# A change to a kernel

A Trainium2 kernel in Tile for eight cores. Each change is traced through the code before it is run; then its result is given, and at the end why.

## The inputs

From the reference program:

~~~python
D_MODEL = 1024
BATCH = 1
SEQ = 1024
DEPTH = 1
CHUNK = 64
WIDTH_A = D_MODEL // 2
HEAD_DIM_A = 128
N_HEADS_A = WIDTH_A // HEAD_DIM_A
CONV_K = 4
WIDTH_B = D_MODEL - WIDTH_A
HEAD_DIM_B = 64
N_HEADS_B = WIDTH_B // HEAD_DIM_B
IDX_HEADS = 8
IDX_DIM = 64
TOPK_KEYS_MAX = 256
Q_BLOCK = 128
REL_BUCKETS = 32
REL_MAX_DIST = 1024
N_EXPERTS = 32
TOP_K = 4
D_FF_EXPERT = 1024
SWIGLU_ALPHA = 1.702
SWIGLU_LIMIT = 7.0
MOE_BLOCK = 128
EPS = 1e-6
IN_SPLITS = (3 * WIDTH_A, WIDTH_A, N_HEADS_A, N_HEADS_A, 3 * WIDTH_B, IDX_HEADS * IDX_DIM, IDX_DIM, IDX_HEADS)
D_IN = 3 * WIDTH_A + WIDTH_A + 2 * N_HEADS_A + 3 * WIDTH_B + IDX_HEADS * IDX_DIM + IDX_DIM + IDX_HEADS
kernel_name = "hybrid_gdn_dsa_moe_block"
_drawn_inputs = setup_float32
def setup_float32(seed: int = 0) -> dict:
    key = jax.random.key(0)
    ks = jax.random.split(key, 24)
    f32 = jnp.float32
    nrm = lambda k, shape, s: jax.random.normal(k, shape, f32) * s
    D = D_MODEL
    return {
        'x': nrm(ks[0], (BATCH, SEQ, D), 1.0),
        'c': nrm(ks[1], (BATCH, D), 1.0),
        'rel_bias': nrm(ks[2], (REL_BUCKETS, N_HEADS_B), 0.5),
        'mod_w': nrm(ks[3], (DEPTH, D, 6 * D), 0.5 * D ** -0.5),
        'mod_b': nrm(ks[4], (DEPTH, 6 * D), 0.02),
        'norm_mix_w': 1.0 + nrm(ks[5], (DEPTH, D), 0.02),
        'norm_ffn_w': 1.0 + nrm(ks[6], (DEPTH, D), 0.02),
        'w_in': nrm(ks[7], (DEPTH, D, D_IN), D ** -0.5),
        'conv_w': nrm(ks[8], (DEPTH, CONV_K, 3 * WIDTH_A), 0.5),
        'a_log': jnp.log(jax.random.uniform(ks[9], (DEPTH, N_HEADS_A), f32, 1.0, 16.0)),
        'dt_bias': nrm(ks[10], (DEPTH, N_HEADS_A), 0.1),
        'gdn_norm_w': 1.0 + nrm(ks[11], (DEPTH, HEAD_DIM_A), 0.02),
        'q_norm_w': 1.0 + nrm(ks[12], (DEPTH, HEAD_DIM_B), 0.02),
        'k_norm_w': 1.0 + nrm(ks[13], (DEPTH, HEAD_DIM_B), 0.02),
        'w_out': nrm(ks[14], (DEPTH, D, D), D ** -0.5),
        'router_w': nrm(ks[15], (DEPTH, D, N_EXPERTS), D ** -0.5),
        'router_b': nrm(ks[16], (DEPTH, N_EXPERTS), 0.01),
        'w1': nrm(ks[17], (DEPTH, N_EXPERTS, D, 2 * D_FF_EXPERT), D ** -0.5),
        'b1': nrm(ks[18], (DEPTH, N_EXPERTS, 2 * D_FF_EXPERT), 0.02),
        'w2': nrm(ks[19], (DEPTH, N_EXPERTS, D_FF_EXPERT, D), D_FF_EXPERT ** -0.5),
        'b2': nrm(ks[20], (DEPTH, N_EXPERTS, D), 0.02),
    }
def setup_float32(seed=0):
    import zlib
    import numpy as np
    out = dict(_drawn_inputs(seed))
    spreads = {}
    factors = {'rel_bias': 3.423,
     'norm_mix_w': 5.654,
     'norm_ffn_w': 12.367,
     'a_log': 3.345,
     'dt_bias': 8.0,
     'gdn_norm_w': 8.0,
     'q_norm_w': 8.0,
     'k_norm_w': 8.0,
     'router_b': 27.218,
     'b1': 27.709,
     'b2': 64.0}
    for name, (base, spread) in spreads.items():
        noise = np.random.default_rng([zlib.crc32(name.encode()), seed]).standard_normal(out[name].shape)
        drawn = base * np.exp(spread * noise) if base else spread * noise
        out[name] = __import__('jax').numpy.asarray(drawn.astype(out[name].dtype))
    for name, factor in factors.items():
        out[name] = (out[name] * factor).astype(out[name].dtype)
    return out
def setup_inputs():
    return {k: jnp.asarray(v).astype(jnp.bfloat16) for k, v in setup_float32(0).items()}
~~~

## The kernel

This version passes the check below. Parts that the changes do not touch are left out, as marked.

~~~python
from contextlib import ExitStack
import ml_dtypes
import numpy as np
import concourse.bass as bass
from concourse import mybir
BF = mybir.dt.bfloat16
FH = mybir.dt.float16
F32 = mybir.dt.float32
I32 = mybir.dt.int32
U8 = mybir.dt.uint8
ALU = mybir.AluOpType
ACT = mybir.ActivationFunctionType
AX = mybir.AxisListType
RG = [list(range(8))]
EPS = 1e-6
NEG = -1e30
CAP = 256
NIT = 17
DBG = None
def input_shard_spec():
    ax = ("core_a", "core_b", "hbm")
    return {
        "mod_w": (None, None, ax),
        "mod_b": (None, ax),
        "w1": (None, ax, None, None),
        "b1": (None, ax, None),
        "w2": (None, ax, None, None),
        "b2": (None, ax, None),
    }
def _bucket(rel):
    n = np.abs(rel)
    b = np.minimum(n, 7)
    for i, t in enumerate([8, 15, 27, 50, 91, 166, 305, 559]):
        b = np.where(n >= t, 8 + i, b)
    return b + np.where(rel > 0, 16, 0)
def _tables():
    bf = ml_dtypes.bfloat16
    p = np.arange(128)
# ... lines 39 to 52 left out
        axis=1,
# ... lines 54 to 72 left out
def _dbg(nc, name, ap):
    if DBG is not None and name in DBG:
        d = nc.dram_tensor("dbg_" + name, list(ap.shape), ap.dtype)
        nc.sync.dma_start(out=d[tuple(slice(None) for _ in ap.shape)], in_=ap)
def kernel(tc, ins, outs):
    nc = tc.nc
    out = outs[0]
    with ExitStack() as top:
        _body(tc, nc, ins, out, top)
def _body(tc, nc, ins, out, top):
# ... lines 83 to 86 left out
    wp = top.enter_context(tc.sbuf_pool(name="wp", bufs=1))
    big = top.enter_context(tc.psum_pool(name="big", bufs=2))
    sm = top.enter_context(tc.psum_pool(name="sm", bufs=1))
    gp = top.enter_context(tc.psum_pool(name="gp", bufs=3))
    def slot(i, shape, name, dt=BF):
        return wp.tile(shape, dt, name=name, tag=f"s{i}")
    def psg(shape, dt=F32, name="pg"):
        return gp.tile(shape, dt, name=name, tag="g")
    def psb(shape, dt=F32, name="pbig"):
        return big.tile(shape, dt, name=name, tag="big", padded_shape=None)
    def pss(shape, dt=F32, name="psm"):
        return sm.tile(shape, dt, name=name, tag="sm")
    mm = nc.tensor.matmul
    cb = cst.tile([128, 1024], BF, name="cb")
    nc.sync.dma_start(out=cb[:], in_=tab["cb"][:, :])
    ident, before, ones, keep, iota = (
        cb[:, 0:128],
        cb[:, 128:256],
        cb[:, 256:384],
        cb[:, 384:512],
        cb[:, 512:768],
    )
    flip, c17 = cb[:, 768:896], cb[:, 896:1024]
    idh = cst.tile([128, 128], FH, name="idh")
    nc.vector.tensor_copy(out=idh[:], in_=ident)
    cf = cst.tile([128, 384], F32, name="cf")
    cm = cst.tile([128, 7, 128], FH, name="cm")
    val = cst.tile([128, 17 + NIT], F32, name="val")
    utri, sgt, onesf = cf[:, 0:128], cf[:, 128:256], cf[:, 256:384]
    NV = 45
    vca = cst.tile([14, 128], BF, name="vca")
    nc.scalar.dma_start(out=vca[0:8, :], in_=ins["c"][0].rearrange("(r p) -> r p", p=128))
    nc.scalar.dma_start(out=vca[8:14, :], in_=ins["mod_b"][0].rearrange("(r p) -> r p", p=128))
    vec = cst.tile([NV - 14, 128], BF, name="vec")
# ... lines 121 to 141 left out
    adt = cst.tile([128, 2, 4], BF, name="adt")
# ... lines 143 to 147 left out
    wg, wkv = wgk[:, :, 0:320], wgk[:, :, 320:448]
    nc.sync.dma_start(out=wkv[:, :, 0:64], in_=wi[:, :, bass.ds(pid * 64 + 2568, 64)])
    nc.sync.dma_start(out=wkv[:, :, 64:128], in_=wi[:, :, bass.ds(pid * 64 + 3080, 64)])
    wki = pm.tile([128, 8, 136], BF, name="wki")
# ... lines 152 to 155 left out
    wq = slot(7, [128, 8, 512], "wq")
    nc.sync.dma_start(out=wq[:], in_=wi[:, :, 2056:2568])
    wba = pm.tile([128, 8, 8], BF, name="wba")
# ... lines 159 to 162 left out
    wz = slot(6, [128, 8, 512], "wz")
# ... lines 164 to 167 left out
    adm = pm.tile([128, 1024], BF, name="adm")
    nc.sync.dma_start(out=adm[:], in_=tab["adm"][:, bass.ds(896 - pid * 128, 1024)])
    oh = pm.tile([32, 1152], BF, name="oh")
    nc.sync.dma_start(out=oh[:], in_=tab["oh"][:, bass.ds(896 - pid * 128, 1152)])
    rb = pm.tile([32, 8], BF, name="rb")
    nc.sync.dma_start(out=rb[:], in_=ins["rel_bias"][:, :])
    vt = cst.tile([128, NV], F32, name="vt")
# ... lines 175 to 180 left out
    ct = cst.tile([128, 8], FH, name="ct")
    ce = cst.tile([128, 8], F32, name="ce")
# ... lines 183 to 190 left out
    modc = cst.tile([128, 6], F32, name="modc")
    nc.vector.tensor_tensor(out=modc[:], in0=mp[:], in1=vt[:, 8:14], op=ALU.add)
    moda = cst.tile([128, 8, 6], F32, name="moda")
# ... lines 194 to 198 left out
    a1 = cst.tile([128, 8], F32, name="a1")
    nc.vector.scalar_tensor_tensor(out=a1[:], in0=mo[:, 8:16], scalar=1.0, in1=vt[:, 14:22], op0=ALU.add, op1=ALU.mult)
    rows = cst.tile([128, 4, 1024], FH, name="rows")
    rc = cst.tile([128, 32], FH, name="rc")
# ... lines 203 to 205 left out
    nc.vector.tensor_copy(out=rc[:, 24:32], in_=mo[:, 40:48])
    def make_rows():
        for j in range(8):
            rp = psg([128, 512])
            for q in range(4):
                b = j * 4 + q
                mm(rp[:, q * 128 : (q + 1) * 128], lhsT=rc[:, b : b + 1].to_broadcast([128, 128]), rhs=ident, start=True, stop=True)
            nc.vector.tensor_copy(out=rows[:, j // 2, (j % 2) * 512 : (j % 2) * 512 + 512], in_=rp[:])
    ssq = cst.tile([128, 8], F32, name="ssq")
    junk = pm.tile([128, 1024], FH, name="junk")
    jk2 = pm.tile([128, 1024], BF, name="jk2", tag="mk")
# ... lines 217 to 222 left out
    nsc = cst.tile([128, 4, 16], F32, name="nsc")
    def rstd_of(dst, src, scale, eps=EPS):
        n = dst.shape[1]
        x, h_, t = nsc[:, 0, 0:n], nsc[:, 1, 0:n], nsc[:, 2, 0:n]
        v = nc.vector
        v.tensor_scalar(out=x, in0=src, scalar1=scale, scalar2=eps, op0=ALU.mult, op1=ALU.add)
        v.tensor_scalar(out=t.bitcast(I32), in0=x.bitcast(I32), scalar1=1, scalar2=None, op0=ALU.arith_shift_right)
        v.tensor_scalar(out=dst.bitcast(I32), in0=t.bitcast(I32), scalar1=-1.0, scalar2=float(0x5F3759DF), op0=ALU.mult, op1=ALU.add)
        v.tensor_scalar(out=h_, in0=x, scalar1=-0.5, scalar2=None, op0=ALU.mult)
        for _ in range(3):
            v.tensor_tensor(out=t, in0=dst, in1=dst, op=ALU.mult)
            v.tensor_tensor(out=t, in0=t, in1=h_, op=ALU.mult)
            v.scalar_tensor_tensor(out=dst, in0=t, scalar=1.5, in1=dst, op0=ALU.add, op1=ALU.mult)
    rst = cst.tile([128, 8], F32, name="rst")
# ... lines 237 to 241 left out
    ht2 = [slot(10 + i, [128, 4, 1024], "ht", FH) for i in range(2)]
    def ht(k, sl=slice(None)):
        return ht2[k // 4][:, k % 4, sl]
    for k in range(8):
        tp = (pss if k % 4 == 3 else psg)([128, 1024], FH)
        for i in range(8):
            nc.tensor.transpose(tp[:, i * 128 : (i + 1) * 128], xh[i // 4][:, i % 4, k * 128 : (k + 1) * 128], idh[:])
        if k % 2 == 0:
            nc.vector.tensor_scalar(out=ht(k), in0=tp[:], scalar1=a1[:, k : k + 1], scalar2=mo[:, k : k + 1], op0=ALU.mult, op1=ALU.add)
        else:
            nc.scalar.activation(ht(k), tp[:], ACT.Identity, bias=mo[:, k : k + 1], scale=a1[:, k : k + 1])
    hto = pm.tile([128, 8, 128], FH, name="hto")
    for i in range(2):
        nc.vector.tensor_copy(out=hto[:, i * 4 : i * 4 + 4], in_=ht2[i][:, :, bass.ds(pid * 128, 128)])
    kip = psb([128, 1024])
    for n in range(2):
        for k in range(8):
            mm(kip[:, n * 512 : (n + 1) * 512], lhsT=wki[:, k, 0:128], rhs=ht(k, slice(n * 512, (n + 1) * 512)), start=k == 0, stop=k == 7)
    kit = pm.tile([128, 1024], FH, name="kit")
    nc.scalar.copy(out=kit[:], in_=kip[:])
    def own(w, lo, n):
        p = pss([128, n])
        for k in range(8):
            mm(p[:], lhsT=hto[:, k], rhs=w[:, k, lo : lo + n], start=k == 0, stop=k == 7)
        return p
    def heads_t(src, scale, name):
        tp = pss([64, 1024], FH)
        for h in range(8):
            nc.tensor.transpose(tp[:, h * 128 : (h + 1) * 128], src[:, h], idh[:])
        r = pm.tile([64, 8, 128], FH, name=name, tag={"qt": "ktm"}.get(name, name))
        rv = r[:].rearrange("p h q -> p (h q)")
        if scale is None:
            nc.scalar.copy(out=rv, in_=tp[:])
        else:
            nc.vector.tensor_scalar(out=rv, in0=tp[:], scalar1=scale, scalar2=0.125, op0=ALU.mult, op1=ALU.mult)
        return r
    qip = pss([128, 4, 128])
    for a in range(4):
        for k in range(8):
            mm(qip[:, a], lhsT=wxq[:, k, a * 128 : (a + 1) * 128], rhs=hto[:, k], start=k == 0, stop=k == 7)
    qit = pm.tile([128, 4, 128], FH, name="qit")
    nc.vector.tensor_copy(out=qit[:], in_=qip[:])
    wip = own(wki, 128, 8)
    wis = pm.tile([128, 8], F32, name="wis")
    nc.vector.tensor_scalar(out=wis[:], in0=wip[:], scalar1=512.0 ** -0.5, scalar2=None, op0=ALU.mult)
    wab = pm.tile([128, 2, 8], F32, name="wab")
    nc.scalar.activation(wab[:, 0], wis[:], ACT.Abs)
    nc.scalar.activation(wab[:, 1], wis[:], ACT.Sign)
    pw = mx.enter_context(tc.sbuf_pool(name="pw", bufs=2))
    rl2 = slot(8, [128, 2, 1024], "rl2", F32)
    sc = pm.tile([128, 1024], F32, name="sc", tag="D")
    for h in range(8):
        pq = slice(64 * (h % 2), 64 * (h % 2) + 64)
        dp = psb([128, 1024])
        for n in range(2):
            c = slice(n * 512, (n + 1) * 512)
            mm(dp[:, c], lhsT=qit[pq, h // 2], rhs=kit[pq, c], start=True, stop=True)
        rl = rl2[:, h % 2]
        nc.scalar.activation(rl, dp[:], ACT.Relu, scale=wab[:, 0, h : h + 1])
        if h == 0:
            nc.vector.tensor_scalar(out=sc[:], in0=rl, scalar1=wab[:, 1, 0:1], scalar2=None, op0=ALU.mult)
        else:
            nc.vector.scalar_tensor_tensor(out=sc[:], in0=rl, scalar=wab[:, 1, h : h + 1], in1=sc[:], op0=ALU.mult, op1=ALU.add)
    hi = pm.tile([128, 1], F32, name="hi")
    lo = pm.tile([128, 1], F32, name="lo")
    nc.vector.tensor_tensor_reduce(out=rl2[:, 0], in0=adm[:], in1=sc[:], scale=1.0, scalar=-3e38, op0=ALU.subtract, op1=ALU.max, accum_out=lo[:])
    nc.vector.tensor_tensor_reduce(out=sc[:], in0=sc[:], in1=adm[:], scale=1.0, scalar=-3e38, op0=ALU.add, op1=ALU.max, accum_out=hi[:])
    _dbg(nc, "sc", sc[:])
    half = pm.tile([128, NIT + 1], F32, name="half")
    rng = pm.tile([128, 1], F32, name="rng")
    nc.vector.tensor_scalar(out=rng[:], in0=hi[:], scalar1=lo[:, 0:1], scalar2=1.0 + 2.0**-10, op0=ALU.add, op1=ALU.mult)
    nc.vector.tensor_scalar(out=half[:], in0=val[:, 16 : 17 + NIT], scalar1=rng[:, 0:1], scalar2=None, op0=ALU.mult)
    nmid = pm.tile([128, NIT + 1], F32, name="nmid")
    nc.vector.scalar_tensor_tensor(out=nmid[:, 0:1], in0=hi[:], scalar=-1.0, in1=half[:, 0:1], op0=ALU.mult, op1=ALU.subtract)
    cnt = pm.tile([128, NIT], F32, name="cnt")
    st = pm.tile([128, NIT], F32, name="st")
    for j in range(NIT):
        nc.scalar.activation(junk[:], sc[:], ACT.Sign, bias=nmid[:, j : j + 1], accum_out=cnt[:, j : j + 1])
        nc.gpsimd.tensor_scalar(out=st[:, j : j + 1], in0=cnt[:, j : j + 1], scalar1=-512.0, scalar2=0.5, op0=ALU.is_ge, op1=ALU.subtract)
        nc.gpsimd.tensor_scalar(out=nmid[:, j + 1 : j + 2], in0=st[:, j : j + 1], scalar1=half[:, j : j + 1], scalar2=nmid[:, j : j + 1], op0=ALU.mult, op1=ALU.add)
    thr = pm.tile([128, 1], F32, name="thr")
    nc.vector.scalar_tensor_tensor(out=thr[:], in0=nmid[:, NIT : NIT + 1], scalar=-1.0, in1=half[:, NIT : NIT + 1], op0=ALU.mult, op1=ALU.add)
    mk = pm.tile([128, 1024], BF, name="mk", tag="mk")
    nc.vector.tensor_scalar(out=mk[:], in0=sc[:], scalar1=thr[:, 0:1], scalar2=NEG, op0=ALU.is_lt, op1=ALU.mult)
    _dbg(nc, "mk", mk[:])
    w1s, w2s = [None] * 4, [None] * 4
    def load_w(e, pool, pre, base):
        a = ins["w1"][0, e].rearrange("(k p) n -> p k n", p=128)
        b = ins["w2"][0, e].rearrange("(k p) n -> p k n", p=128)
        w1s[e], w2s[e] = [], []
        for i in range(4):
            t = pool.tile([128, 2, 2048], BF, name="w1", tag=f"{pre}{base + i}")
            for k in range(2):
                nc.sync.dma_start(out=t[:, k], in_=a[:, 2 * i + k])
            w1s[e].append(t)
        for i in range(2):
            t = pool.tile([128, 4, 1024], BF, name="w2", tag=f"{pre}{base + 4 + i}")
            for k in range(2):
                nc.sync.dma_start(out=t[:, 2 * k : 2 * k + 2], in_=b[:, 4 * i + 2 * k : 4 * i + 2 * k + 2])
            w2s[e].append(t)
    kvp = psb([128, 8, 128])
    for i in range(8):
        for k in range(8):
            mm(kvp[:, i], lhsT=ht(k, slice(i * 128, (i + 1) * 128)), rhs=wkv[:, k], start=k == 0, stop=k == 7)
    bap = pss([128, 8, 8])
    for i in range(8):
        for k in range(8):
            mm(bap[:, i], lhsT=ht(k, slice(i * 128, (i + 1) * 128)), rhs=wba[:, k], start=k == 0, stop=k == 7)
    ba = pm.tile([128, 8, 8], F32, name="ba")
    nc.vector.tensor_copy(out=ba[:], in_=bap[:])
    vsb = pm.tile([128, 8, 64], FH, name="vsb")
    nc.scalar.copy(out=vsb[:], in_=kvp[:, :, 64:128])
    ksq = pm.tile([128, 8, 64], F32, name="ksq", tag="qsq")
    nc.scalar.activation(ksq[:], kvp[:, :, 0:64], ACT.Square)
    krs = pm.tile([128, 8], F32, name="krs")
    nc.vector.reduce_sum(krs[:], ksq[:], axis=AX.X)
    rstd_of(krs[:], krs[:], 1.0 / 64)
    kn = pm.tile([128, 8, 64], FH, name="kn")
    nc.vector.tensor_tensor(out=kn[:], in0=kvp[:, :, 0:64], in1=krs[:].unsqueeze(2).to_broadcast([128, 8, 64]), op=ALU.mult)
    ktp = pss([64, 1024], FH)
    for i in range(8):
        nc.tensor.transpose(ktp[:, i * 128 : (i + 1) * 128], kn[:, i], idh[:])
    ktm = pm.tile([64, 1024], FH, name="ktm", tag="ktm")
    nc.vector.tensor_scalar(out=ktm[:], in0=ktp[:], scalar1=vt[0:64, 32:33], scalar2=None, op0=ALU.mult)
    kta = pm.tile([64, 8, 1024], FH, name="kta", tag="K")
    va = slot(0, [128, 8, 512], "va", FH)
    with tc.collective(replica_groups=RG, shared_outs=[kta[:], va[:]], sems=1) as cc:
        inc = cc.remote_dma_broadcast_einops(va[:], vsb[:].rearrange("p i d -> p (i d)"), remote_sem=cc.sems[0], repeat="R p f -> S p R f")
        inc += cc.remote_dma_broadcast_einops(kta[:], ktm[:], remote_sem=cc.sems[0], repeat="R p f -> S p R f")
        cc.wait_inc(cc.sems[0], inc, acquire=[kta[:], va[:]])
    _dbg(nc, "kta", kta[:])
    qp = own(wq, 0, 512)
    qpv = qp[:].rearrange("p (h d) -> p h d", h=8)
    qsq = pm.tile([128, 8, 64], F32, name="qsq", tag="qsq")
    nc.scalar.activation(qsq[:], qpv, ACT.Square)
    qrs = pm.tile([128, 8], F32, name="qrs")
    nc.vector.reduce_sum(qrs[:], qsq[:], axis=AX.X)
    rstd_of(qrs[:], qrs[:], 1.0 / 64)
    qn = pm.tile([128, 8, 64], FH, name="qn")
    nc.vector.tensor_tensor(out=qn[:], in0=qpv, in1=qrs[:].unsqueeze(2).to_broadcast([128, 8, 64]), op=ALU.mult)
    qt = heads_t(qn, vt[0:64, 31:32], "qt")
    strip = nc.dram_tensor("strip", [8, 1152], BF)
    ss = pm.tile([8, 1152], BF, name="ss")
    for n in range(0, 1152, 384):
        bp = pss([8, 384])
        mm(bp[:], lhsT=rb[:], rhs=oh[:, n : n + 384], start=True, stop=True)
        nc.scalar.copy(out=ss[:, n : n + 384], in_=bp[:])
    nc.sync.dma_start(out=strip[:, :], in_=ss[:])
    b4 = slot(7, [128, 4, 1024], "bias")
    sv = strip[:, :]
    def load_bias(h):
        nc.sync.dma_start(out=b4[:, h % 4], in_=bass.AP(sv.tensor, h * 1152, [[1, 128], [1, 1024]]))
    for h in range(4):
        load_bias(h)
    make_rows()
    ybuf = nc.dram_tensor("ybuf", [1152, 1024], FH)
    zt = pm.tile([128, 1024], FH, name="zt", tag="qsq")
    nc.gpsimd.memset(zt[:], 0.0)
    for i in range(9):
        nc.gpsimd.dma_start(out=ybuf[i * 128 : (i + 1) * 128, :], in_=zt[:])
    b1r = pm.tile([32, 256], BF, name="b1r")
    nc.gpsimd.dma_start(out=b1r[:], in_=ins["b1"][0].rearrange("e (j f) -> (e j) f", f=256))
    b1t = cst.tile([128, 2, 32], F32, name="b1t")
    bp = psg([128, 2, 32], BF)
    for j in range(2):
        nc.tensor.transpose(bp[:, j], b1r[:, bass.ds(j, 128, step=2)], ident[0:32, 0:32])
    nc.vector.tensor_copy(out=b1t[:, 0], in_=bp[:, 0])
    nc.vector.tensor_scalar(out=b1t[:, 1], in0=bp[:, 1], scalar1=1.0, scalar2=None, op0=ALU.add)
    wo = [slot(2 + i, [128, 4, 1024], "wo") for i in range(2)]
    for i in range(2):
        for k in range(2):
            nc.sync.dma_start(out=wo[i][:, 2 * k : 2 * k + 2], in_=ins["w_out"][0].rearrange("(k p) n -> p k n", p=128)[:, 4 * i + 2 * k : 4 * i + 2 * k + 2])
    xo = pm.tile([128, 1024], BF, name="xo")
    nc.sync.dma_start(out=xo[:], in_=ins["x"][0, bass.ds(pid * 128, 128), :])
    rw = pm.tile([128, 8, 32], BF, name="rw")
    nc.sync.dma_start(out=rw[:], in_=ins["router_w"][0].rearrange("(k p) n -> p k n", p=128))
    rbi = pm.tile([1, 32], BF, name="rbi")
    nc.sync.dma_start(out=rbi[:], in_=ins["router_b"][:, :])
    wof = [slot(4 + i, [128, 4, 1024], "wof", FH) for i in range(2)]
    for i in range(2):
        for k in range(4):
            nc.vector.tensor_tensor(out=wof[i][:, k], in0=wo[i][:, k], in1=rows[:, 0], op=ALU.mult)
    def bc(ap, n):
        return ap.unsqueeze(2).to_broadcast([128, 8, n])
    al = pm.tile([128, 2], F32, name="al")
    nc.vector.tensor_copy(out=al[:, 0:1], in_=adt[:, 0, bass.ds(hd, 1)])
    nc.vector.tensor_copy(out=al[:, 1:2], in_=adt[:, 1, bass.ds(hd, 1)])
    gb = pm.tile([128, 2, 8], F32, name="gb")
    nc.vector.tensor_copy(out=gb[:, 0], in_=ba[:, :, bass.ds(hd, 1)].rearrange("p i o -> p (i o)"))
    nc.vector.tensor_scalar(out=gb[:, 1], in0=ba[:, :, bass.ds(hd + 4, 1)].rearrange("p i o -> p (i o)"), scalar1=al[:, 1:2], scalar2=None, op0=ALU.add)
    beta = pm.tile([128, 8], F32, name="beta")
    nc.scalar.activation(beta[:], gb[:, 0], ACT.Exp, scale=-1.0)
    nc.vector.tensor_scalar(out=beta[:], in0=beta[:], scalar1=1.0, scalar2=None, op0=ALU.add)
    nc.vector.reciprocal(beta[:], beta[:])
    ea = pm.tile([128, 1], F32, name="ea")
    nc.scalar.activation(ea[:], al[:, 0:1], ACT.Exp)
    g = pm.tile([128, 8], F32, name="g")
    ab = pm.tile([128, 8], F32, name="ab")
# ... lines 440 to 444 left out
    nc.vector.tensor_scalar(out=g[:], in0=g[:], scalar1=ea[:, 0:1], scalar2=-1.0, op0=ALU.mult, op1=ALU.mult)
    _dbg(nc, "g", g[:])
    gcp = psg([128, 16])
    mm(gcp[:, 0:8], lhsT=utri, rhs=g[:], start=True, stop=True)
    mm(gcp[:, 8:16], lhsT=onesf, rhs=g[:], start=True, stop=True)
    gc = pm.tile([128, 16], F32, name="gc")
    nc.vector.tensor_copy(out=gc[:], in_=gcp[:])
    egc = pm.tile([128, 16], F32, name="egc")
    nc.scalar.activation(egc[:], gc[:], ACT.Exp)
    edl = pm.tile([128, 8], F32, name="edl")
    nc.vector.tensor_tensor(out=edl[:], in0=gc[:, 8:16], in1=gc[:, 0:8], op=ALU.subtract)
    nc.scalar.activation(edl[:], edl[:], ACT.Exp)
    gm = pm.tile([128, 8, 128], F32, name="gm", tag="gm")
    for n in range(8):
        nc.vector.tensor_scalar(out=gm[:, n], in0=utri, scalar1=g[:, n : n + 1], scalar2=None, op0=ALU.mult)
    et = pm.tile([128, 8, 128], FH, name="et")
    for n in range(2):
        s = slice(n * 4, n * 4 + 4)
        gdp = psg([128, 4, 128])
        mm(gdp[:], lhsT=sgt, rhs=gm[:, s], start=True, stop=False)
        mm(gdp[:], lhsT=ident, rhs=keep.unsqueeze(1).to_broadcast([128, 4, 128]), start=False, stop=True)
        nc.scalar.activation(et[:, s], gdp[:], ACT.Exp)
    _dbg(nc, "et", et[:])
    dg = pm.tile([128, 12, 128], BF, name="dg", tag="dg")
    for j in range(12):
        nc.vector.tensor_scalar(out=dg[:, j], in0=ident, scalar1=vt[:, 33 + j : 34 + j], scalar2=None, op0=ALU.mult)
    uu = []
    for t, (lo_, w) in enumerate([(0, 128), (128, 128), (256, 64)]):
        us = pm.tile([w, 1028], FH, name=f"us{t}", tag=f"us{t}")
        nc.gpsimd.memset(us[:, 0:4], 0.0)
        u = pm.tile([w, 8, 128], FH, name=f"u{t}", tag=f"u{t}")
        for n in range(2):
            up = psg([w, 512])
            for k in range(8):
                mm(up[:], lhsT=wg[:, k, lo_ : lo_ + w], rhs=ht(k, slice(n * 512, (n + 1) * 512)), start=k == 0, stop=k == 7)
            nc.scalar.copy(out=us[:, 4 + n * 512 : 516 + n * 512], in_=up[:])
        for n in range(2):
            cp = psg([w, 512])
            for j in range(4):
                mm(cp[:], lhsT=dg[0:w, t * 4 + j, 0:w], rhs=us[:, 1 + j + n * 512 : 1 + j + (n + 1) * 512], start=j == 0, stop=j == 3)
            nc.scalar.activation(u[:, n * 4 : n * 4 + 4].rearrange("p i q -> p (i q)"), cp[:], ACT.Silu)
        uu.append(u)
    qT, kT, vT = uu
    _dbg(nc, "kT", kT[:])
    zp = own(wz, 0, 512)
    zs = pm.tile([128, 512], FH, name="zs")
    nc.scalar.activation(zs[:], zp[:], ACT.Silu)
    sq = pm.tile([128, 2, 1024], BF, name="sq", tag="gm")
    nc.gpsimd.tensor_tensor(out=sq[:, 0], in0=qT[:].rearrange("p i q -> p (i q)"), in1=qT[:].rearrange("p i q -> p (i q)"), op=ALU.mult)
    nc.gpsimd.tensor_tensor(out=sq[:, 1], in0=kT[:].rearrange("p i q -> p (i q)"), in1=kT[:].rearrange("p i q -> p (i q)"), op=ALU.mult)
    nrp = psg([128, 16])
    for j in range(16):
        mm(nrp[:, j : j + 1], lhsT=sq[:, j // 8, (j % 8) * 128 : (j % 8 + 1) * 128], rhs=ones[:, 0:1], start=True, stop=True)
    nr = pm.tile([128, 16], F32, name="nr")
    nc.vector.tensor_copy(out=nr[:], in_=nrp[:])
    rstd_of(nr[:], nr[:], 1.0)
    rq, rk = nr[:, 0:8], nr[:, 8:16]
    fs = pm.tile([128, 3, 8], F32, name="fs")
    nc.vector.tensor_tensor(out=fs[:, 0], in0=rk, in1=beta[:], op=ALU.mult)
    nc.vector.tensor_tensor(out=fs[:, 1], in0=fs[:, 0], in1=egc[:, 0:8], op=ALU.mult)
    nc.vector.tensor_tensor(out=fs[:, 2], in0=rk, in1=edl[:], op=ALU.mult)
    kp = psg([128, 8, 128], FH)
    for i in range(8):
        nc.tensor.transpose(kp[:, i], kT[:, i], idh[:])
    g4 = slot(11, [128, 4, 8, 128], "g4", FH)
    k4 = [pm.tile([128, 8, 128], FH, name=f"k4{j}", tag=t) for j, t in enumerate(["us0", "us1"])] + [g4[:, 0], g4[:, 1]]
    nc.vector.tensor_tensor(out=k4[0][:], in0=kp[:], in1=bc(rk, 128), op=ALU.mult)
    for j in range(3):
        nc.vector.tensor_tensor(out=k4[1 + j] if j else k4[1][:], in0=kp[:], in1=bc(fs[:, j], 128), op=ALU.mult)
    vp2 = psg([128, 8, 64], FH)
    for i in range(8):
        nc.tensor.transpose(vp2[:, i], vT[:, i], idh[0:64, 0:64])
    bv = pm.tile([128, 8, 64], FH, name="bv")
    nc.vector.tensor_tensor(out=bv[:], in0=vp2[:], in1=bc(beta[:], 64), op=ALU.mult)
    kh = pm.tile([128, 2, 8, 128], FH, name="kh", tag="dg")
    for j in range(2):
        tp = psg([128, 8, 128], FH)
        for i in range(8):
            nc.tensor.transpose(tp[:, i], k4[j][:, i], idh[:])
        if j == 0:
            nc.scalar.copy(out=kh[:, j], in_=tp[:])
        else:
            nc.scalar.mul(out=kh[:, j], in_=tp[:], mul=-1.0)
    nl = g4[:, 2]
    at = pm.tile([128, 8, 128], FH, name="at", tag="u2")
    for src_, dst in ((kh[:, 1], nl), (qT, at[:])):
        for n in range(2):
            lp = psg([128, 4, 128])
            for i in range(4):
                mm(lp[:, i], lhsT=kh[:, 0, n * 4 + i], rhs=src_[:, n * 4 + i], start=True, stop=True)
            nc.vector.tensor_tensor(out=dst[:, n * 4 : n * 4 + 4], in0=lp[:], in1=et[:, n * 4 : n * 4 + 4], op=ALU.mult)
    pass
    T = pm.tile([128, 8, 128], FH, name="T", tag="us0")
    TT = pm.tile([128, 8, 128], FH, name="TT", tag="us1")
    nlm = slot(10, [128, 4, 8, 128], "nlm", FH)
    W = pm.tile([128, 8, 128], FH, name="W", tag="us2")
    idb = idh[:].unsqueeze(1).to_broadcast([128, 4, 128])
    for lv in range(7):
        nm_ = nlm[:, lv % 4]
        (nc.vector if lv < 2 else nc.gpsimd).tensor_tensor(out=nm_, in0=nl, in1=cm[:, lv].unsqueeze(1).to_broadcast([128, 8, 128]), op=ALU.mult)
        for hf in range(2):
            s = slice(hf * 4, hf * 4 + 4)
            if lv == 0:
                nc.vector.tensor_tensor(out=TT[:, s], in0=nm_[:, s], in1=idb, op=ALU.add)
                ta = psg([128, 4, 128])
                for i in range(hf * 4, hf * 4 + 4):
                    mm(ta[:, i % 4], lhsT=nm_[:, i], rhs=idh[:], start=True, stop=True)
                nc.vector.tensor_tensor(out=T[:, s], in0=ta[:], in1=idb, op=ALU.add)
                continue
            w1p = psg([128, 4, 128])
            for i in range(hf * 4, hf * 4 + 4):
                mm(w1p[:, i % 4], lhsT=nm_[:, i], rhs=T[:, i], start=True, stop=True)
            nc.scalar.copy(out=W[:, s], in_=w1p[:])
            tb = psg([128, 4, 128])
            for i in range(hf * 4, hf * 4 + 4):
                mm(tb[:, i % 4], lhsT=W[:, i], rhs=TT[:, i], start=True, stop=True)
            if lv < 6:
                ta = psg([128, 4, 128])
                for i in range(hf * 4, hf * 4 + 4):
                    mm(ta[:, i % 4], lhsT=TT[:, i], rhs=W[:, i], start=True, stop=True)
                nc.vector.tensor_tensor(out=T[:, s], in0=T[:, s], in1=ta[:], op=ALU.add)
            nc.vector.tensor_tensor(out=TT[:, s], in0=TT[:, s], in1=tb[:], op=ALU.add)
    _dbg(nc, "T", T[:])
    nw = pm.tile([128, 8, 128], FH, name="nw", tag="u1")
    for n in range(2):
        wp_ = psg([128, 4, 128])
        for i in range(4):
            mm(wp_[:, i], lhsT=k4[2][:, n * 4 + i], rhs=TT[:, n * 4 + i], start=True, stop=True)
        nc.scalar.mul(out=nw[:, n * 4 : n * 4 + 4], in_=wp_[:], mul=-1.0)
    S = pm.tile([128, 9, 64], FH, name="S")
    vn = pm.tile([128, 8, 64], FH, name="vn")
    nc.gpsimd.memset(S[:, 0], 0.0)
    for n in range(8):
        vnp = psg([128, 64])
        mm(vnp[:], lhsT=TT[:, n], rhs=bv[:, n], start=True, stop=False)
        mm(vnp[:], lhsT=nw[:, n], rhs=S[:, n], start=False, stop=True)
        nc.vector.tensor_copy(out=vn[:, n], in_=vnp[:])
        if n < 7:
            snp = psg([128, 64])
            mm(snp[:], lhsT=k4[3][:, n], rhs=vn[:, n], start=True, stop=True)
            nc.vector.scalar_tensor_tensor(out=S[:, n + 1], in0=S[:, n], scalar=egc[:, 8 + n : 9 + n], in1=snp[:], op0=ALU.mult, op1=ALU.add)
    oa = psg([128, 8, 64])
    ob = psg([128, 8, 64])
    for n in range(8):
        mm(oa[:, n], lhsT=qT[:, n], rhs=S[:, n], start=True, stop=True)
        mm(ob[:, n], lhsT=at[:, n], rhs=vn[:, n], start=True, stop=True)
    rqs = pm.tile([128, 8], F32, name="rqs")
    nc.vector.tensor_scalar(out=rqs[:], in0=rq, scalar1=128.0 ** -0.5, scalar2=None, op0=ALU.mult)
    oc = pm.tile([128, 8, 64], F32, name="oc", tag="et")
    nc.vector.tensor_tensor(out=oc[:], in0=oa[:], in1=bc(egc[:, 0:8], 64), op=ALU.mult)
    nc.vector.tensor_tensor(out=oc[:], in0=ob[:], in1=oc[:], op=ALU.add)
    og = pm.tile([128, 8, 64], FH, name="og")
    nc.vector.tensor_tensor(out=og[:], in0=oc[:], in1=bc(rqs[:], 64), op=ALU.mult)
    _dbg(nc, "og", og[:])
    oo = pm.tile([128, 8, 64], FH, name="oo")
    with tc.collective(replica_groups=RG, shared_outs=[oo[:]], sems=1) as cc:
        inc = cc.remote_dma_broadcast_einops(oo[:], og[:], remote_sem=cc.sems[0], rearrange="R P S F -> S P R F")
        cc.wait_inc(cc.sems[0], inc, acquire=[oo[:]])
    _dbg(nc, "oo", oo[:])
    lms = slot(8, [128, 2, 1024], "lms", F32)
    ppt = slot(6, [128, 4, 1024], "ppt", FH)
    yb = pm.tile([128, 8, 64], FH, name="yb")
    for h in range(8):
        lp = psb([128, 1024])
        for n in range(2):
            s = slice(n * 512, (n + 1) * 512)
            mm(lp[:, s], lhsT=qt[:, h], rhs=kta[:, h, s], start=True, stop=False)
            mm(lp[:, s], lhsT=flip, rhs=b4[:, h % 4, s], start=False, stop=True)
        if h < 4:
            load_bias(h + 4)
        nm = pw.tile([128, 1], F32, name="nm")
        lm = lms[:, h % 2]
# ... lines 617 to 619 left out
        sme = pw.tile([128, 1], F32, name="sme")
        nc.scalar.activation(pe, lm, ACT.Exp, bias=nm[:, 0:1], accum_out=sme[:])
        ptp = pss([128, 1024], FH)
        for i in range(8):
            nc.tensor.transpose(ptp[:, i * 128 : (i + 1) * 128], pe[:, i * 128 : (i + 1) * 128], idh[:])
        pt = ppt[:, 2 + h % 2]
        nc.vector.tensor_copy(out=pt, in_=ptp[:])
        op = pss([128, 64])
        for i in range(8):
            mm(op[:], lhsT=pt[:, i * 128 : (i + 1) * 128], rhs=va[:, h, i * 64 : (i + 1) * 64], start=i == 0, stop=i == 7)
        nc.vector.reciprocal(sme[:], sme[:])
        nc.vector.tensor_scalar(out=yb[:, h], in0=op[:], scalar1=sme[:, 0:1], scalar2=None, op0=ALU.mult)
    _dbg(nc, "yb", yb[:])
    load_w(0, wp, "s", 0)
    load_w(1, wp, "s", 6)
    _dbg(nc, "rows", rows[:])
    o4 = oo[:].rearrange("p (h r) f -> p h (r f)", h=4)
    osq = pm.tile([128, 4, 128], F32, name="osq", tag="qsq")
    nc.vector.tensor_tensor(out=osq[:], in0=o4, in1=o4, op=ALU.mult)
    ors = pm.tile([128, 4], F32, name="ors")
    nc.vector.reduce_sum(ors[:], osq[:], axis=AX.X)
    rstd_of(ors[:], ors[:], 1.0 / 128)
    nc.vector.tensor_tensor(out=osq[:], in0=o4, in1=ors[:].unsqueeze(2).to_broadcast([128, 4, 128]), op=ALU.mult)
    ya = pm.tile([128, 4, 128], FH, name="ya")
    nc.vector.tensor_tensor(out=ya[:], in0=osq[:], in1=zs[:].rearrange("p (h d) -> p h d", h=4), op=ALU.mult)
    yt = pm.tile([128, 8, 128], FH, name="yt", tag="kit")
    tp = pss([128, 8, 128], FH)
    ybv = yb[:].rearrange("p (a b) d -> p a (b d)", b=2)
    for j in range(4):
        nc.tensor.transpose(tp[:, j], ya[:, j], idh[:])
        nc.tensor.transpose(tp[:, 4 + j], ybv[:, j], idh[:])
    nc.vector.tensor_scalar(out=yt[:, 0:4], in0=tp[:, 0:4], scalar1=vt[:, 30:31], scalar2=None, op0=ALU.mult)
    nc.scalar.copy(out=yt[:, 4:8], in_=tp[:, 4:8])
    rp = psb([128, 1024])
    for n in range(2):
        for k in range(8):
            mm(rp[:, n * 512 : (n + 1) * 512], lhsT=yt[:, k], rhs=wof[k // 4][:, k % 4, n * 512 : (n + 1) * 512], start=k == 0, stop=False)
        mm(rp[:, n * 512 : (n + 1) * 512], lhsT=ident, rhs=xo[:, n * 512 : (n + 1) * 512], start=False, stop=True)
    x1 = cst.tile([128, 1024], F32, name="x1")
    _dbg(nc, "x1", x1[:])
    h2 = me.tile([128, 1024], FH, name="h2")
    s1 = pm.tile([128, 3], F32, name="s1")
    nc.scalar.activation(junk[:, 0:512], rp[:, 0:512], ACT.Square, accum_out=s1[:, 1:2])
    nc.scalar.copy(out=x1[:], in_=rp[:])
    hf_ = pm.tile([128, 1024], FH, name="hf", tag="D")
    nc.vector.tensor_tensor(out=hf_[:], in0=rp[:], in1=rows[:, 2], op=ALU.mult)
    nc.vector.tensor_tensor_reduce(out=junk[:, 512:1024], in0=x1[:, 512:1024], in1=x1[:, 512:1024], scale=1.0, scalar=0.0, op0=ALU.mult, op1=ALU.add, accum_out=s1[:, 2:3])
    nc.vector.tensor_tensor(out=s1[:, 0:1], in0=s1[:, 1:2], in1=s1[:, 2:3], op=ALU.add)
    rstd_of(s1[:, 0:1], s1[:, 0:1], 1.0 / 1024)
    nc.vector.scalar_tensor_tensor(out=h2[:], in0=hf_[:], scalar=s1[:, 0:1], in1=rows[:, 1], op0=ALU.mult, op1=ALU.add)
    tp = pss([128, 8, 128], FH)
    for k in range(8):
        nc.tensor.transpose(tp[:, k], h2[:, k * 128 : (k + 1) * 128], idh[:])
    h2t = pm.tile([128, 8, 128], FH, name="h2t", tag="adm")
    nc.scalar.copy(out=h2t[:], in_=tp[:])
    lgp = pss([128, 32])
    for k in range(8):
        mm(lgp[:], lhsT=h2t[:, k], rhs=rw[:, k], start=k == 0, stop=False)
    mm(lgp[:], lhsT=ones[0:1, :], rhs=rbi[:], start=False, stop=True)
    lg = pm.tile([128, 32], F32, name="lg")
    nc.vector.tensor_copy(out=lg[:], in_=lgp[:])
    _dbg(nc, "lg", lg[:])
    m8 = pm.tile([128, 8], F32, name="m8")
    nc.vector.max(out=m8[:], in_=lg[:])
    nm1 = pm.tile([128, 1], F32, name="nm1")
    nc.vector.tensor_scalar(out=nm1[:], in0=m8[:, 0:1], scalar1=-1.0, scalar2=None, op0=ALU.mult)
    eg = pm.tile([128, 32], F32, name="eg")
    nc.scalar.activation(eg[:], lg[:], ACT.Exp, bias=nm1[:, 0:1])
    gs = pm.tile([128, 1], F32, name="gs")
    gt = me.tile([128, 32], F32, name="gt")
# ... lines 690 to 692 left out
    ga = cst.tile([128, 8, 32], F32, name="ga")
    h2loc = nc.dram_tensor("h2loc", [128, 1024], FH)
    h2all = nc.dram_tensor("h2all", [1024, 1024], FH)
    with tc.collective(replica_groups=RG, shared_outs=[ga[:], h2all[:, :]], sems=2) as cc:
# ... lines 697 to 699 left out
        cc.wait_inc(cc.sems[1], inh, acquire=[h2all[:, :]])
    _dbg(nc, "ga", ga[:])
    mx.close()
    stm.close()
    gl = me.tile([128, 4, 8], F32, name="gl")
    nc.vector.tensor_copy(out=gl[:].rearrange("p e i -> p i e"), in_=ga[:, :, bass.ds(pid * 4, 4)])
    sel = me.tile([128, 4, 8], BF, name="sel")
    nc.vector.tensor_scalar(out=sel[:], in0=gl[:], scalar1=0.0, scalar2=None, op0=ALU.is_gt)
    selv = sel[:].rearrange("p e i -> p (e i)")
    cp = pss([1, 32])
    mm(cp[:], lhsT=ones[:, 0:1], rhs=selv, start=True, stop=True)
    cn = me.tile([1, 4, 4], F32, name="cn")
# ... lines 712 to 717 left out
    ci = me.tile([1, 4, 4], I32, name="ci")
# ... lines 719 to 726 left out
    scu = me.tile([128, 4, 8], BF, name="scu")
# ... lines 728 to 733 left out
    pos = me.tile([128, 32], F32, name="pos")
    nc.vector.tensor_scalar(out=pos[:], in0=selv, scalar1=1e6, scalar2=-1e6, op0=ALU.mult, op1=ALU.add)
    nc.vector.tensor_tensor(out=pos[:], in0=pos[:], in1=pp[:], op=ALU.add)
    vals = me.tile([128, 32, 5], BF, name="vals")
# ... lines 738 to 744 left out
    trash = me.tile([128, 1], F32, name="trash")
    nc.vector.tensor_scalar(out=trash[:], in0=val[:, 0:1], scalar1=-1.0, scalar2=-1024.0, op0=ALU.mult, op1=ALU.add)
    ohs = me.tile([128, 8, 256], BF, name="ohs")
    def slots(e, ps, idx, gate):
# ... lines 749 to 754 left out
        ipc = me.tile([128, 2, 5], F32, name="ipc")
        nc.vector.tensor_copy(out=ipc[:], in_=ip[:, :, 0:5])
        tok = me.tile([128, 2, 2], F32, name="tok")
# ... lines 758 to 763 left out
    idx = me.tile([128, 4, 2, 2], I32, name="idx")
    gate = me.tile([128, 4, 2], F32, name="gate")
# ... lines 766 to 768 left out
    ac = mr.tile([128, 2, 8, 256], FH, name="ac")
    nc.gpsimd.memset(ac[:], 0.0)
    gg = mr.tile([128, 4, 256], F32, name="gg")
    sg = mr.tile([128, 4, 256], F32, name="sg")
    ll = mr.tile([128, 4, 256], F32, name="ll")
    for t in (sg, ll):
        nc.gpsimd.memset(t[:], 0.0)
    ys = mr.tile([128, 4, 1024], FH, name="ys")
    nc.gpsimd.memset(ys[:], 0.0)
    hgt = mr.tile([128, 4, 1024], FH, name="hg")
    b2r = mr.tile([128, 4, 1024], BF, name="b2r")
    nc.gpsimd.memset(b2r[:], 0.0)
    for j in range(2):
        nc.scalar.dma_start(out=b2r[j : j + 1], in_=ins["b2"][:, :, :])
    def gather(e, ix):
        for s in range(2):
            nc.gpsimd.indirect_dma_start(out=hgt[:, (2 * e + s) % 4], out_offset=None, in_=h2all[:, :], in_offset=bass.IndirectOffsetOnAxis(ap=ix[:, 0, s : s + 1], axis=0))
    he = [mr.tile([128, 8, 256], BF, name=f"he{i}") for i in range(2)]
    def tokens_t(e):
        for s in range(2):
            tp = pss([128, 8, 128], FH)
            for k in range(8):
                nc.tensor.transpose(tp[:, k], hgt[:, (2 * e + s) % 4, k * 128 : (k + 1) * 128], idh[:])
            nc.scalar.copy(out=he[e % 2][:, :, s * 128 : (s + 1) * 128], in_=tp[:])
    def ffn(e, ix, gt_, dyn):
        def d(ap, en, k):
            return ap.shape_from_register(sr[en, k]) if dyn else ap
        w1, w2 = w1s[e], w2s[e]
# ... lines 797 to 808 left out
        for s in range(2):
# ... lines 810 to 812 left out
            for n in range(2):
                c = slice(n * 512, (n + 1) * 512)
                yc = yp[:, c].shape_from_register(sr["pe", 4 + e]) if dd else yp[:, c]
                def mv(ap):
                    return ap.shape_from_register(sr["pe", 4 + e]) if dd else ap
                mm(yc, lhsT=c17, rhs=mv(b2r[:, e, c]), start=True, stop=False)
# ... lines 819 to 835 left out
    with tc.If(ov > CAP):
        posp = mr.tile([128, 32], F32, name="posp")
        idxp = mr.tile([128, 2, 2], I32, name="idxp")
        gatep = mr.tile([128, 2], F32, name="gatep")
# ... lines 840 to 873 left out
~~~

## The check

Each version is built for the chip and then run in the instruction-level simulator with its race detector on. The run must end, and the outputs must be finite and agree with the reference within bounds. A version can fail by a data race, a semaphore race, a deadlock, NaN or inf, wrong values, a read of memory that it has not written, or a refusal by the build. The simulator fills memory that was never written with NaN and refuses most reads of bytes that still belong to an earlier tile. Tile gives a tile its slot at its first write; tiles of one tag take their slots in the order in which the code first writes them, while other ready work may be reordered; a deadlock over slots is found when the kernel is built. The race detector takes semaphore waits and drains, with what follows from them, as order. Queue order serves between TensorE's matmuls and transposes, except in the row-tile case below; on another engine it does not order a compute instruction's write after an earlier compute instruction's read, whatever the distance. It also counts as data races, when nothing orders them, two engines on one PSUM bank and 32-partition quadrant, reads included; two matmuls from different row tiles of one tiling mode into one bank and quadrant; and two Pool instructions in which different Q7 cores both read or both write the same 16 partitions, the cores being counted from each operand's start partition. A wait on an engine's compute instruction covers its earlier compute instructions. Most reads of SBUF or PSUM bytes last written under another tensor's name are refused, padding included.

## Change 1, to the kernel above

~~~diff
--- before.py
+++ after.py
@@ -307,6 +307,27 @@
     nc.vector.tensor_tensor_reduce(out=rl2[:, 0], in0=adm[:], in1=sc[:], scale=1.0, scalar=-3e38, op0=ALU.subtract, op1=ALU.max, accum_out=lo[:])
     nc.vector.tensor_tensor_reduce(out=sc[:], in0=sc[:], in1=adm[:], scale=1.0, scalar=-3e38, op0=ALU.add, op1=ALU.max, accum_out=hi[:])
     _dbg(nc, "sc", sc[:])
+    dg = pm.tile([128, 12, 128], BF, name="dg", tag="dg")
+    for j in range(12):
+        nc.vector.tensor_scalar(out=dg[:, j], in0=ident, scalar1=vt[:, 33 + j : 34 + j], scalar2=None, op0=ALU.mult)
+    uu = []
+    for t, (lo_, w) in enumerate([(0, 128), (128, 128), (256, 64)]):
+        us = pm.tile([w, 1028], FH, name=f"us{t}", tag=f"us{t}")
+        nc.gpsimd.memset(us[:, 0:4], 0.0)
+        u = pm.tile([w, 8, 128], FH, name=f"u{t}", tag=f"u{t}")
+        for n in range(2):
+            up = psg([w, 512])
+            for k in range(8):
+                mm(up[:], lhsT=wg[:, k, lo_ : lo_ + w], rhs=ht(k, slice(n * 512, (n + 1) * 512)), start=k == 0, stop=k == 7)
+            nc.vector.tensor_copy(out=us[:, 4 + n * 512 : 516 + n * 512], in_=up[:])
+        for n in range(2):
+            cp = psg([w, 512])
+            for j in range(4):
+                mm(cp[:], lhsT=dg[0:w, t * 4 + j, 0:w], rhs=us[:, 1 + j + n * 512 : 1 + j + (n + 1) * 512], start=j == 0, stop=j == 3)
+            nc.scalar.activation(u[:, n * 4 : n * 4 + 4].rearrange("p i q -> p (i q)"), cp[:], ACT.Silu)
+        uu.append(u)
+    qT, kT, vT = uu
+    _dbg(nc, "kT", kT[:])
     half = pm.tile([128, NIT + 1], F32, name="half")
     rng = pm.tile([128, 1], F32, name="rng")
     nc.vector.tensor_scalar(out=rng[:], in0=hi[:], scalar1=lo[:, 0:1], scalar2=1.0 + 2.0**-10, op0=ALU.add, op1=ALU.mult)
@@ -370,29 +391,6 @@
         inc += cc.remote_dma_broadcast_einops(kta[:], ktm[:], remote_sem=cc.sems[0], repeat="R p f -> S p R f")
         cc.wait_inc(cc.sems[0], inc, acquire=[kta[:], va[:]])
     _dbg(nc, "kta", kta[:])
-    qp = own(wq, 0, 512)
-    qpv = qp[:].rearrange("p (h d) -> p h d", h=8)
-    qsq = pm.tile([128, 8, 64], F32, name="qsq", tag="qsq")
-    nc.scalar.activation(qsq[:], qpv, ACT.Square)
-    qrs = pm.tile([128, 8], F32, name="qrs")
-    nc.vector.reduce_sum(qrs[:], qsq[:], axis=AX.X)
-    rstd_of(qrs[:], qrs[:], 1.0 / 64)
-    qn = pm.tile([128, 8, 64], FH, name="qn")
-    nc.vector.tensor_tensor(out=qn[:], in0=qpv, in1=qrs[:].unsqueeze(2).to_broadcast([128, 8, 64]), op=ALU.mult)
-    qt = heads_t(qn, vt[0:64, 31:32], "qt")
-    strip = nc.dram_tensor("strip", [8, 1152], BF)
-    ss = pm.tile([8, 1152], BF, name="ss")
-    for n in range(0, 1152, 384):
-        bp = pss([8, 384])
-        mm(bp[:], lhsT=rb[:], rhs=oh[:, n : n + 384], start=True, stop=True)
-        nc.scalar.copy(out=ss[:, n : n + 384], in_=bp[:])
-    nc.sync.dma_start(out=strip[:, :], in_=ss[:])
-    b4 = slot(7, [128, 4, 1024], "bias")
-    sv = strip[:, :]
-    def load_bias(h):
-        nc.sync.dma_start(out=b4[:, h % 4], in_=bass.AP(sv.tensor, h * 1152, [[1, 128], [1, 1024]]))
-    for h in range(4):
-        load_bias(h)
     make_rows()
     ybuf = nc.dram_tensor("ybuf", [1152, 1024], FH)
     zt = pm.tile([128, 1024], FH, name="zt", tag="qsq")
@@ -417,10 +415,6 @@
     nc.sync.dma_start(out=rw[:], in_=ins["router_w"][0].rearrange("(k p) n -> p k n", p=128))
     rbi = pm.tile([1, 32], BF, name="rbi")
     nc.sync.dma_start(out=rbi[:], in_=ins["router_b"][:, :])
-    wof = [slot(4 + i, [128, 4, 1024], "wof", FH) for i in range(2)]
-    for i in range(2):
-        for k in range(4):
-            nc.vector.tensor_tensor(out=wof[i][:, k], in0=wo[i][:, k], in1=rows[:, 0], op=ALU.mult)
     def bc(ap, n):
         return ap.unsqueeze(2).to_broadcast([128, 8, n])
     al = pm.tile([128, 2], F32, name="al")
@@ -465,30 +459,6 @@
         mm(gdp[:], lhsT=ident, rhs=keep.unsqueeze(1).to_broadcast([128, 4, 128]), start=False, stop=True)
         nc.scalar.activation(et[:, s], gdp[:], ACT.Exp)
     _dbg(nc, "et", et[:])
-    dg = pm.tile([128, 12, 128], BF, name="dg", tag="dg")
-    for j in range(12):
-        nc.vector.tensor_scalar(out=dg[:, j], in0=ident, scalar1=vt[:, 33 + j : 34 + j], scalar2=None, op0=ALU.mult)
-    uu = []
-    for t, (lo_, w) in enumerate([(0, 128), (128, 128), (256, 64)]):
-        us = pm.tile([w, 1028], FH, name=f"us{t}", tag=f"us{t}")
-        nc.gpsimd.memset(us[:, 0:4], 0.0)
-        u = pm.tile([w, 8, 128], FH, name=f"u{t}", tag=f"u{t}")
-        for n in range(2):
-            up = psg([w, 512])
-            for k in range(8):
-                mm(up[:], lhsT=wg[:, k, lo_ : lo_ + w], rhs=ht(k, slice(n * 512, (n + 1) * 512)), start=k == 0, stop=k == 7)
-            nc.scalar.copy(out=us[:, 4 + n * 512 : 516 + n * 512], in_=up[:])
-        for n in range(2):
-            cp = psg([w, 512])
-            for j in range(4):
-                mm(cp[:], lhsT=dg[0:w, t * 4 + j, 0:w], rhs=us[:, 1 + j + n * 512 : 1 + j + (n + 1) * 512], start=j == 0, stop=j == 3)
-            nc.scalar.activation(u[:, n * 4 : n * 4 + 4].rearrange("p i q -> p (i q)"), cp[:], ACT.Silu)
-        uu.append(u)
-    qT, kT, vT = uu
-    _dbg(nc, "kT", kT[:])
-    zp = own(wz, 0, 512)
-    zs = pm.tile([128, 512], FH, name="zs")
-    nc.scalar.activation(zs[:], zp[:], ACT.Silu)
     sq = pm.tile([128, 2, 1024], BF, name="sq", tag="gm")
     nc.gpsimd.tensor_tensor(out=sq[:, 0], in0=qT[:].rearrange("p i q -> p (i q)"), in1=qT[:].rearrange("p i q -> p (i q)"), op=ALU.mult)
     nc.gpsimd.tensor_tensor(out=sq[:, 1], in0=kT[:].rearrange("p i q -> p (i q)"), in1=kT[:].rearrange("p i q -> p (i q)"), op=ALU.mult)
@@ -601,6 +571,29 @@
         inc = cc.remote_dma_broadcast_einops(oo[:], og[:], remote_sem=cc.sems[0], rearrange="R P S F -> S P R F")
         cc.wait_inc(cc.sems[0], inc, acquire=[oo[:]])
     _dbg(nc, "oo", oo[:])
+    qp = own(wq, 0, 512)
+    qpv = qp[:].rearrange("p (h d) -> p h d", h=8)
+    qsq = pm.tile([128, 8, 64], F32, name="qsq", tag="qsq")
+    nc.scalar.activation(qsq[:], qpv, ACT.Square)
+    qrs = pm.tile([128, 8], F32, name="qrs")
+    nc.vector.reduce_sum(qrs[:], qsq[:], axis=AX.X)
+    rstd_of(qrs[:], qrs[:], 1.0 / 64)
+    qn = pm.tile([128, 8, 64], FH, name="qn")
+    nc.vector.tensor_tensor(out=qn[:], in0=qpv, in1=qrs[:].unsqueeze(2).to_broadcast([128, 8, 64]), op=ALU.mult)
+    qt = heads_t(qn, vt[0:64, 31:32], "qt")
+    strip = nc.dram_tensor("strip", [8, 1152], BF)
+    ss = pm.tile([8, 1152], BF, name="ss")
+    for n in range(0, 1152, 384):
+        bp = pss([8, 384])
+        mm(bp[:], lhsT=rb[:], rhs=oh[:, n : n + 384], start=True, stop=True)
+        nc.scalar.copy(out=ss[:, n : n + 384], in_=bp[:])
+    nc.sync.dma_start(out=strip[:, :], in_=ss[:])
+    b4 = slot(7, [128, 4, 1024], "bias")
+    sv = strip[:, :]
+    def load_bias(h):
+        nc.sync.dma_start(out=b4[:, h % 4], in_=bass.AP(sv.tensor, h * 1152, [[1, 128], [1, 1024]]))
+    for h in range(4):
+        load_bias(h)
     lms = slot(8, [128, 2, 1024], "lms", F32)
     ppt = slot(6, [128, 4, 1024], "ppt", FH)
     yb = pm.tile([128, 8, 64], FH, name="yb")
@@ -632,6 +625,13 @@
     _dbg(nc, "yb", yb[:])
     load_w(0, wp, "s", 0)
     load_w(1, wp, "s", 6)
+    zp = own(wz, 0, 512)
+    zs = pm.tile([128, 512], FH, name="zs")
+    nc.scalar.activation(zs[:], zp[:], ACT.Silu)
+    wof = [slot(4 + i, [128, 4, 1024], "wof", FH) for i in range(2)]
+    for i in range(2):
+        for k in range(4):
+            nc.vector.tensor_tensor(out=wof[i][:, k], in0=wo[i][:, k], in1=rows[:, 0], op=ALU.mult)
     _dbg(nc, "rows", rows[:])
     o4 = oo[:].rearrange("p (h r) f -> p h (r f)", h=4)
     osq = pm.tile([128, 4, 128], F32, name="osq", tag="qsq")
~~~

### Trace

1. The hunks, in the diff's order.
 - After the two `tensor_tensor_reduce` lines, the `dg`, `us{t}`, `u{t}` convolution block is inserted. It uses pm tags dg, us0-2 and u0-2, PSUM tag g, and reads `wg`, `ht`, `vt`. The PSUM-to-`us` copy goes from ScalarE to VectorE.
 - The block `qp`…`load_bias` leaves the place after the collective of `kta` and `va`. It uses sm PSUM, tags qsq and ktm, DRAM `strip`, and slot s7 (`wq`, then `b4`).
 - `wof` (tags s4, s5) leaves the place before `al`.
 - The old convolution block and `zp`/`zs` leave the place before `sq`.
 - The `qp`…`load_bias` block comes back after the `oo` collective.
 - `zp`, `zs` and `wof` come back after `load_w(0, wp, "s", 0)` and `load_w(1, wp, "s", 6)`.

2. Convolution, early. Does any input come later than its new place? `dg` reads `ident` and `vt`; `up` reads `wg` and `ht(k, …)`, which is already read by `kip`. `us[:, 0:4]` is set by `nc.gpsimd.memset`, and columns 4 to 1027 by the two copies: n=0 writes 4:516, n=1 writes 516:1028. The last read, j=3, n=1, is 516:1028, inside the tile. The new copy is VectorE reading fp32 PSUM and writing fp16 SBUF; the Trainium skill lets VectorE read PSUM in any dtype. Closed by those lines.

3. Do the tags of that block still succeed one another properly? `kh` takes dg, `T` and `k4[0]` take us0, `at` takes u2 and `nw` takes u1, all written later than the block. Each previous tile's readers also stand earlier in the code. Tag order is kept.

4. `qp` block after `oo`. Readers of `qt`, `b4` and `load_bias` are in the head loop, still later. `wq` in s7 is read by `qp` before `b4`'s first write in s7. In tag qsq the order becomes `ksq`, `zt`, `qsq`, `osq`; `zt` ends with the nine stores to `ybuf`, independent of `qsq`. In tag ktm, `ktm` is read by the broadcast before `qt`. `hto` and `rb`/`oh` are pm tiles still open until `stm.close()`. No reversed use here.

5. `zp` in its new place: does `wz` still own s6? `wz = slot(6, …)`, `ppt = slot(6, …)`, and pool `wp` has `bufs=1`. `ppt` is first written in the head loop at the latest by `nc.vector.tensor_copy(out=pt, in_=ptp[:])`, h=0. That write needs the release of `wz`, which depends on all its accessors, the matmuls of `zp = own(wz, 0, 512)` included; these are now after the loop.

6. Could the scheduler move `zp` ahead to break this? `own` takes its PSUM from `pss`, pool `sm`, `bufs=1`, tag "sm". Tiles of one tag are first written in code order, so `zp` comes after h=0's `op = pss([128, 64])`, and that `op` is written by matmuls with `lhsT=pt`, a part of `ppt`. Chain: `ppt` write waits for `wz` release; release waits for `zp`; `zp` waits for the sm slot after `op`; `op` waits for `ppt`. The cycle is closed, with no outside escape. The left-out `pe` lines do not matter to it.

7. `wof` in its new place. `load_w(0, wp, "s", 0)` writes tags s0 to s5: w1 in s0 to s3 and w2 in s4, s5. `wof` is tag s4, s5 and is now first written after those w2 tiles. So `wof` needs the release of expert 0's w2, whose use is in `ffn` (`w1, w2 = w1s[e], w2s[e]`), partly left out. The expert phase depends on `h2`, hence on `rp`, which reads `wof[k // 4]`.

8. There is a second knot at s2 and s3: `wo` occupies them, and expert 0's w1 pieces 2 and 3 wait for `wo`'s readers, which are the `wof` multiplications. These wait on s4, s5, held by w2 until the expert work. That agrees with step 7: a cycle independent of that in step 6, given the expert 0 use of its weights.

9. Remaining places: `zs` is read by `ya` and `wof` by `rp`, both after the new lines, so names are defined. The moved tiles keep their shapes and tags, so growth of space is nil. No operand shape is illegal in the printed lines.

10. Ranking: the s6/sm cycle of step 6 holds on every order that tag order allows, and it is found while slots are allotted at build, before any value or race is seen. The s4/s5 cycle points the same way. Forecast: a deadlock over slots.

Verdict before the run: it deadlocks (chance of passing: 2 in 100).

### Result

The version deadlocked.

~~~text
concourse.bass_interp.DeadlockException: Deadlock detected!
Tile w1_1739 (needed by I-1740, InstDMACopy from kernel.py::356) is waiting for a slot of tag 's0' of pool 'wp' (bufs=1); all of that tag's slots are held by va_856.
Tile w1_1745 (needed by I-1746, InstDMACopy from kernel.py::356) is waiting for a slot of tag 's2' of pool 'wp' (bufs=1); all of that tag's slots are held by wo_929.
Tile w1_1748 (needed by I-1749, InstDMACopy from kernel.py::356) is waiting for a slot of tag 's3' of pool 'wp' (bufs=1); all of that tag's slots are held by wo_930.
Tile w1_2608 (needed by I-2609, InstDMACopy from kernel.py::356) is waiting for a slot of tag 's1' of pool 'wp' (bufs=1); all of that tag's slots are held by w1_1742.
Tile w1_2874 (needed by I-2875, InstDMACopy from kernel.py::356) is waiting for a slot of tag 's9' of pool 'wp' (bufs=1); all of that tag's slots are held by w1_1766.
Tile wof_1786 (needed by I-1788, InstTensorTensor from kernel.py::634) is waiting for a slot of tag 's4' of pool 'wp' (bufs=1); all of that tag's slots are held by w2_1751.
Tile wof_1787 (needed by I-1792, InstTensorTensor from kernel.py::634) is waiting for a slot of tag 's5' of pool 'wp' (bufs=1); all of that tag's slots are held by w2_1754.
Tile w1_1760 (needed by I-1761, InstDMACopy from kernel.py::356) is waiting for a slot of tag 's7' of pool 'wp' (bufs=1); all of that tag's slots are held by bias_1479.
Tile w1_1763 (needed by I-1764, InstDMACopy from kernel.py::356) is waiting for a slot of tag 's8' of pool 'wp' (bufs=1); all of that tag's slots are held by lms_1484.
Tile ppt_1485 (needed by I-1497, InstActivation from kernel.py::614) is waiting for a slot of tag 's6' of pool 'wp' (bufs=1); all of that tag's slots are held by wz_170.
Tile pbig_1615 (needed by I-1616, InstMatmult from kernel.py::604) is waiting for a slot of tag 'big' of pool 'big' (bufs=2); all of that tag's slots are held by pbig_1551, pbig_1583.
[cut]
~~~

## Trying a fix

Steps 6 and 8 found both cycles: `ppt_1485` waits for `wz_170` in `s6`; `wof_1786` and `wof_1787` wait for `w2_1751` and `w2_1754`, while `w1_1745` and `w1_1748` wait for `wo_929` and `wo_930`. Both late blocks must precede the head loop and `load_w`. The message is cut.

~~~diff
--- before.py
+++ after.py
@@ -595,4 +595,11 @@
     for h in range(4):
         load_bias(h)
+    zp = own(wz, 0, 512)
+    zs = pm.tile([128, 512], FH, name="zs")
+    nc.scalar.activation(zs[:], zp[:], ACT.Silu)
+    wof = [slot(4 + i, [128, 4, 1024], "wof", FH) for i in range(2)]
+    for i in range(2):
+        for k in range(4):
+            nc.vector.tensor_tensor(out=wof[i][:, k], in0=wo[i][:, k], in1=rows[:, 0], op=ALU.mult)
     lms = slot(8, [128, 2, 1024], "lms", F32)
     ppt = slot(6, [128, 4, 1024], "ppt", FH)
@@ -626,11 +633,4 @@
     load_w(0, wp, "s", 0)
     load_w(1, wp, "s", 6)
-    zp = own(wz, 0, 512)
-    zs = pm.tile([128, 512], FH, name="zs")
-    nc.scalar.activation(zs[:], zp[:], ACT.Silu)
-    wof = [slot(4 + i, [128, 4, 1024], "wof", FH) for i in range(2)]
-    for i in range(2):
-        for k in range(4):
-            nc.vector.tensor_tensor(out=wof[i][:, k], in0=wo[i][:, k], in1=rows[:, 0], op=ALU.mult)
     _dbg(nc, "rows", rows[:])
     o4 = oo[:].rearrange("p (h r) f -> p h (r f)", h=4)
~~~

`zp` now takes its `sm` slot before any `ptp`, so `wz` is released without the head loop. `wof` is written before the w2 tiles of `s4` and `s5`, and its multiplications free `wo` for w1. Shapes, tags and space stay the same. The deadlock may have hidden a race or wrong value in the early convolution or the late `qp` block; the printed lines show none, so a pass is likely. Chance of passing: 90 in 100.

The patched version passed the check.

The run confirms that the patched version builds and passes; it was not run on a chip. It cures both cycles, though no run tested either move alone. "Both late blocks must precede the head loop" is too strong: by the printed lines `wof` need only precede `load_w(0, wp, "s", 0)`. Early convolution and late `qp` block stay. The places of `zp` and `wof` after `load_w` are given up, though both blocks still stand later than they did before the change. No other place needs mending.

## Why change 1 failed

The rule comes from Tile's slot allotment: pool `wp` has `bufs=1`, tiles of one tag are first written in code order, and a slot is released only after its holder's last access. No access of a holder may therefore depend, directly or through other tiles, on the next tile of that tag. Before the change, `zp` read `wz` ahead of the head loop, and the `wof` products read `wo` and filled s4 and s5 ahead of `load_w`.

On a chip. The build stops while the instructions are being ordered, so no program exists and nothing reaches a chip.

The trace in hindsight. The forecast of a deadlock over slots was right, and for the real cause. Steps 5 and 6 decided the first cycle and steps 7 and 8 the second; they hold. Step 7 leaned on the partly left-out `ffn` for the use of w2 and said so. Step 5 left the first writer of `ppt` open with "at the latest"; the message names an `InstActivation`, which leaves the chain intact.

The patched version has neither cycle and keeps the early convolution and the late `qp` block, so the conclusions of steps 2 to 4 stand under this check.

To carry over. When a block that reads a tile in a single-slot tag is moved down, look for a later tile of that tag that is first written before the move's new place. If there is one, check that the block does not depend on it, through its data or because the block's own PSUM tag queues behind users of that later tile. Do the same for weight prefetches that take the slots of tiles still to be written or read.
